# A change to a kernel

A Trainium2 kernel in raw Bass. Each change is traced through the code before it is run; then its result is given, and at the end why.

## The inputs

From the reference program:

~~~python
D_MODEL = 1024
BATCH = 1
SEQ = 256
DEPTH = 1
DEC_BATCH = 8
DEC_SEQ = 1
PAST_LEN = 2048
PAGE_SIZE = 128
A_GROUPS = ((128, 1), (512, 4), (2048, 16))
N_A_GROUPS = len(A_GROUPS)
A_HEADS = 8
A_HEAD_DIM = 64
A_ROT_DIM = A_HEAD_DIM // 4
A_BAND = 128
A_SCALE = A_HEAD_DIM ** -0.5
ROPE_THETA = 500000.0
R_HEADS = 4
R_QK_DIM = D_MODEL // R_HEADS
R_V_DIM = 2 * R_QK_DIM
R_CHUNK = 128
R_THETA = 10000.0
D_FF = ((8 * D_MODEL // 3 + 127) // 128) * 128
EPS = 1e-6
NEG = -1e30
A_QKV_W = N_A_GROUPS * A_HEADS * A_HEAD_DIM
R_QK_W = R_HEADS * R_QK_DIM
R_V_W = R_HEADS * R_V_DIM
SPLIT_SIZES = (A_QKV_W, A_QKV_W, A_QKV_W, R_QK_W, R_QK_W, R_V_W, R_V_W, D_MODEL, D_MODEL)
SPLIT_POINTS = tuple(sum(SPLIT_SIZES[:i + 1]) for i in range(len(SPLIT_SIZES) - 1))
D_IN = sum(SPLIT_SIZES)
kernel_name = 'hybrid_dilated_retention_macaron_step'
_drawn_inputs = setup_inputs
def setup_inputs(seed: int = 0) -> dict:
    key = jax.random.key(seed)
    ks = jax.random.split(key, 19)
    f32 = jnp.float32
    def nrm(k, shape, scale):
        return jax.random.normal(k, shape, f32) * scale
    def gain(k, n):
        return 1.0 + 0.05 * jax.random.normal(k, (DEPTH, n), f32)
    kv_tail = (2, A_HEADS, A_HEAD_DIM)
    return {
        'x_prompt': nrm(ks[0], (BATCH, SEQ, D_MODEL), 1.0),
        'x_sample': nrm(ks[1], (DEC_BATCH, DEC_SEQ, D_MODEL), 1.0),
        'cache_kv_a0': nrm(ks[2], (DEPTH, DEC_BATCH, min(A_GROUPS[0][0], PAST_LEN)) + kv_tail, 1.0),
        'cache_kv_a1': nrm(ks[3], (DEPTH, DEC_BATCH, min(A_GROUPS[1][0], PAST_LEN)) + kv_tail, 1.0),
        'cache_kv_a2': nrm(ks[4], (DEPTH, DEC_BATCH, min(A_GROUPS[2][0], PAST_LEN)) + kv_tail, 1.0),
        'state_ret': nrm(ks[5], (DEPTH, DEC_BATCH, R_HEADS, R_QK_DIM, R_V_DIM), 0.5),
        'ffn1_norm': gain(ks[6], D_MODEL),
        'ffn1_in': nrm(ks[7], (DEPTH, D_MODEL, 2 * D_FF), D_MODEL ** -0.5),
        'ffn1_out': nrm(ks[8], (DEPTH, D_FF, D_MODEL), D_FF ** -0.5),
        'mix_norm': gain(ks[9], D_MODEL),
        'w_in': nrm(ks[10], (DEPTH, D_MODEL, D_IN), D_MODEL ** -0.5),
        'a_q_norm': gain(ks[11], A_HEAD_DIM),
        'a_k_norm': gain(ks[12], A_HEAD_DIM),
        'w_pa': nrm(ks[13], (DEPTH, A_HEADS * A_HEAD_DIM, D_MODEL), (A_HEADS * A_HEAD_DIM) ** -0.5),
        'w_pb': nrm(ks[14], (DEPTH, R_V_W, D_MODEL), R_V_W ** -0.5),
        'w_o': nrm(ks[15], (DEPTH, D_MODEL, D_MODEL), D_MODEL ** -0.5),
        'ffn2_norm': gain(ks[16], D_MODEL),
        'ffn2_in': nrm(ks[17], (DEPTH, D_MODEL, 2 * D_FF), D_MODEL ** -0.5),
        'ffn2_out': nrm(ks[18], (DEPTH, D_FF, D_MODEL), D_FF ** -0.5),
    }
def setup_inputs(seed=0):
    import zlib
    import numpy as np
    out = dict(_drawn_inputs(seed))
    spreads = {}
    factors = {'a_q_norm': 8.0, 'ffn2_norm': 3.014}
    for name, (base, spread) in spreads.items():
        noise = np.random.default_rng([zlib.crc32(name.encode()), seed]).standard_normal(out[name].shape)
        drawn = base * np.exp(spread * noise) if base else spread * noise
        out[name] = jnp.asarray(drawn.astype(out[name].dtype))
    for name, factor in factors.items():
        out[name] = (out[name] * factor).astype(out[name].dtype)
    return out
~~~

## The kernel

This version passes the check below. Parts that the changes do not touch are left out, as marked.

~~~python
from contextlib import ExitStack
import numpy as np
import concourse.bass as bass
from concourse import mybir
F32 = mybir.dt.float32
F32R = mybir.dt.float32r
ALU = mybir.AluOpType
ACT = mybir.ActivationFunctionType
AX = mybir.AxisListType
P = 128
D = 1024
KD = D // P
S = 256
B = 8
# ... lines 15 to 23 left out
RH, RQ, RV = 4, 256, 512
# ... lines 25 to 113 left out
def trunk_step(nc, xT, tables, gains, w16, w11, cache0, cache1, cache2, state_in,
               yT, kT_out, v_out, ret_out, kv0_out, kv1_out, kv2_out, state_out):
    caches, kv_outs = (cache0, cache1, cache2), (kv0_out, kv1_out, kv2_out)
    with ExitStack() as ctx:
# ... lines 118 to 234 left out
        qk_sq_done, qk_ms_psum, qk_rms_done, qk_rinv_done = (
            sem("qk_sq_done"), sem("qk_ms_psum"), sem("qk_rms_done"), sem("qk_rinv_done"))
# ... lines 237 to 242 left out
        os_psum, os_out = sem("os_psum"), sem("os_out")
# ... lines 244 to 272 left out
        def load_half(act, q, j, it=0):
# ... lines 274 to 277 left out
        def hi_half(act, q, j, it=0):
# ... lines 279 to 283 left out
        def lo_half(dve, q, j, it=0):
# ... lines 285 to 288 left out
        def act_ahead(act, q, j, it=0):
# ... lines 290 to 296 left out
        def dve_ahead(dve, q, j, it=0):
# ... lines 298 to 304 left out
        def pe_wait_half(pe, q, j, it=0):
            pe.wait_ge(lo_done, 4 * q + j + 1 + 4 * it)
        def pe_wait_acc(pe, ph, local, keep, it=0):
# ... lines 308 to 315 left out
        def pe_wide_half(pe, ph, qq, j, it=0, wait_x=None, between=None):
# ... lines 317 to 325 left out
        def pe_fo_quad(pe, ph, m, bank, it=0):
# ... lines 327 to 336 left out
        def dve_sum_square(dve, r, m, it=0):
# ... lines 338 to 343 left out
        def act_square(act, r, m, it=0):
# ... lines 345 to 377 left out
        def act_fi_quad(act, ph, qq, it=0):
# ... lines 379 to 388 left out
        def dve_fi_quad(dve, ph, qq, it=0):
# ... lines 390 to 401 left out
        def pool_fi_quad(pool, ph, qq, it=0):
# ... lines 403 to 413 left out
        def act_fo_quad(act, ph, m, it=0, norm=None):
# ... lines 415 to 421 left out
        def dve_add_x(dve, ph, m, factor, bank, it=0):
# ... lines 423 to 425 left out
        def dve_fo_quad(dve, ph, m, it=0, norm=None):
# ... lines 427 to 526 left out
            if h:
                dve.wait_ge(o_psum, h)
            nc.vector.tensor_tensor(a_dec[:, 0:S], bank4[:, 0:S], decay(h, 0, S), ALU.mult).then_inc(adec_done, 1)
            nc.vector.tensor_tensor(a_dec[:, S:S + P], bank4[:, S:S + P], decay(h, 0, P),
                                    ALU.mult).then_inc(adec_done, 1)
        def pe_ret_o(pe, h):
            pe.wait_ge(adec_done, 2 * h + 2)
            if h:
                pe.wait_ge(snew_out, 2 * h)
            for e in range(4):
                out = aux67[:, e // 2, (e % 2) * S:(e % 2 + 1) * S]
                cols = slice(h * RV + e * P, h * RV + (e + 1) * P)
                nc.tensor.matmul(out, v_ret[:, 0, cols], a_dec[:, 0:S], start=True, stop=False)
                last = nc.tensor.matmul(out[:, P:S], v_ret[:, 1, cols], a_dec[:, S:S + P], start=False, stop=True)
            last.then_inc(o_psum, 1)
        def act_ret_o(act, h):
            act.wait_ge(o_psum, h + 1)
            if h:
                act.wait_ge(ob_done, h)
            src = aux67[:].rearrange("p c (e f) -> p (c e) f", e=2)
            nc.scalar.activation(o_ret[:], src, ACT.Copy).then_inc(o_out, 1)
            nc.scalar.activation(o_sq[:], src, ACT.Square).then_inc(osq_done, 1)
        def dve_ret_sum(dve, h):
            dve.wait_ge(osq_done, h + 1)
            if h:
                dve.wait_ge(oms_psum, h)
            nc.vector.tensor_reduce(o_sum[:], o_sq[:].rearrange("p e f -> p f e"), AX.X, ALU.add).then_inc(osum_done, 1)
        def pe_ret_sum(pe, h):
            pe.wait_ge(osum_done, h + 1)
            pe.wait_ge(kdec_done, 2 * h + 2)
            nc.tensor.matmul(bank5[:, 0:S], ones, o_sum[:], start=True, stop=True).then_inc(oms_psum, 1)
        def act_ret_rms(act, h):
            act.wait_ge(oms_psum, h + 1)
            if h:
                act.wait_ge(ob_done, h)
            nc.scalar.activation(o_rms[:], bank5[:, 0:S], ACT.Sqrt, bias=eps, scale=1.0 / RV).then_inc(orms_done, 1)
        def dve_ret_norm(dve, ph, h):
            dve.wait_ge(orms_done, h + 1)
            nc.vector.reciprocal(o_rms[:], o_rms[:]).then_inc(orinv_done, 1)
            dve.wait_ge(orinv_done, h + 1)
            nc.vector.tensor_tensor(o_ret[:], o_ret[:], o_rms[:].unsqueeze(1).to_broadcast([P, 4, S]),
                                    ALU.mult).then_inc(on_done, 1)
            dve.wait_ge(on_done, h + 1)
            dve.wait_ge(out_of["dve"], ph.out0 + 4 * h + 4)
            nc.vector.tensor_tensor(ob[:, 4 * h:4 * h + 4, 0:S], ob[:, 4 * h:4 * h + 4, 0:S], o_ret[:],
                                    ALU.mult).then_inc(ob_done, 1)
        def pe_ret_state(pe, h):
            pe.wait_ge(kdec_done, 2 * h + 2)
            pe.wait_ge(osq_done, h + 1)
            for p in range(2):
                for c in range(2):
                    last = nc.tensor.matmul(aux67[:, p], k_dec[:, c, p * P:(p + 1) * P],
                                            v_ret[:, c, h * RV:(h + 1) * RV], start=c == 0, stop=c == 1)
            last.then_inc(snew_psum, 1)
        def act_ret_state(act, h):
            act.wait_ge(snew_psum, h + 1)
            if h:
                act.wait_ge(ret_stored, 16 * h)
            for p in range(2):
                nc.scalar.activation(s_new[:, p], aux67[:, p], ACT.Copy).then_inc(snew_out, 1)
        def act_gr_tile(act, ph, t):
            act.wait_ge(pe_half, 4 * ph.q0 + t + 1)
            if t >= 2:
                act.wait_ge(out_of["dve"], ph.out0 + t - 1)
            nc.scalar.activation(sig[:, t % 2], acc[t % 4][:, 0:T], ACT.Sigmoid).then_inc(sig_done, 1)
        def dve_gr_tile(dve, ph, t):
            dve.wait_ge(sig_done, t + 1)
            nc.vector.tensor_tensor(ob[:, t], sig[:, t % 2], acc[t % 4][:, 0:T], ALU.mult).then_inc(out_of["dve"], 1)
        def qk_tile(t, it):
            return qk[:, t] if not moving(it) else qk[:, bass.ds(t + 4 * it, 1)].squeeze(1)
        def act_qk_evac(act, ph, qq, j, it=0):
            t = 4 * qq + j
            act.wait_ge(pe_half, 4 * ph.q0 + t + 1 + 4 * it)
            if t >= 2:
                act.wait_ge(qk_ms_psum, t - 1 + 4 * it)
            nc.scalar.activation(qk_sq[:, j % 2], acc[j][:, 0:T], ACT.Square).then_inc(qk_sq_done, 1)
            col = 3 * KD + (0 if t < AT else 1)
            nc.scalar.activation(qk_tile(t, it), acc[j][:, 0:T], ACT.Copy,
                                 scale=gain[:, col:col + 1]).then_inc(out_of["act"], 1)
        def pe_qk_ms(pe, t, it=0):
# ... lines 607 to 614 stand in the diff
                             start=True, stop=True).then_inc(qk_ms_psum, 1)
        def act_qk_rms(act, quad, it=0):
            act.wait_ge(qk_ms_psum, 4 * quad + 4 + 4 * it)
            if quad:
                act.wait_ge(qk_rinv_done, quad + it)
            nc.scalar.activation(qk_rms[:], bank7[:, 128:128 + T], ACT.Sqrt, bias=eps,
                                 scale=1.0 / AE).then_inc(qk_rms_done, 1)
        def dve_qk_rinv(dve, quad, it=0):
            dve.wait_ge(qk_rms_done, quad + 1 + it)
            if quad:
                dve.wait_ge(qk_spread, 4 * quad + 4 * it)
            nc.vector.reciprocal(qk_rinv[:], qk_rms[:]).then_inc(qk_rinv_done, 1)
        def pe_qk_rot(pe, ph, t, it=0):
            pe.wait_ge(out_of["act"], ph.out0 + t + 1 + 4 * it)
            if t:
                pe.wait_ge(qk_sin, t + 4 * it)
            nc.tensor.matmul(bank4[:, 0:T], turn, qk_tile(t, it), start=True, stop=True).then_inc(qk_rot_psum, 1)
        def pool_qk_rot(pool, ph, t):
            pool.wait_ge(out_of["act"], ph.out0 + t + 1)
            nc.gpsimd.tensor_tensor(rot_c[:, t % 2], qk[:, t], const("cos_a"), ALU.mult).then_inc(qk_cos, 1)
            pool.wait_ge(qk_sin, t + 1)
            pool.wait_ge(qk_cos, t + 1)
            nc.gpsimd.tensor_tensor(qk[:, t], rot_c[:, t % 2], rot_s[:, t % 2], ALU.add).then_inc(qk_turned, 1)
        def dve_qk_sin(dve, t, it=0):
            dve.wait_ge(qk_rot_psum, t + 1 + 4 * it)
            if t >= 2:
                dve.wait_ge(qk_turned, t - 1 + 4 * it)
            nc.vector.tensor_tensor(rot_s[:, t % 2], bank4[:, 0:T], const("sin_a"), ALU.mult).then_inc(qk_sin, 1)
        def pe_qk_spread(pe, t, it=0):
            pe.wait_ge(qk_rinv_done, t // 4 + 1 + it)
            if t:
                pe.wait_ge(qk_done, t + 4 * it)
            j = t % 4
            rows = slice(32 * j, 32 * j + 32)
            nc.tensor.matmul(bank5[:, 0:T], const("spread")[rows], qk_rinv[rows], start=True, stop=True).then_inc(qk_spread, 1)
        def dve_qk_norm(dve, t, it=0):
            dve.wait_ge(qk_spread, t + 1 + 4 * it)
            dve.wait_ge(qk_turned, t + 1 + 4 * it)
            nc.vector.tensor_tensor(qk_tile(t, it), qk_tile(t, it), bank5[:, 0:T], ALU.mult).then_inc(qk_done, 1)
        def sp_state_load(sp, b, h, it=0):
            src = state_in[bass.ds(b + it, 1), h].squeeze(0) if moving(it) else state_in[b + it, h]
            src = src.rearrange("(p r) e -> p (r e)", r=2)
            if b:
                sp.wait_ge(state_stored[h], 16 * b + 16 * it)
            sp.dma_start(state[:, h], src).then_inc(state_in_sem[h], 16)
        def sp_state_store(sp, b, h, it=0):
            sp.wait_ge(os_psum, 4 * b + h + 1 + 4 * it)
            dst = state_out[b + it, h] if not moving(it) else state_out[bass.ds(b + it, 1), h].squeeze(0)
            sp.dma_start(dst.rearrange("(p r) e -> p (r e)", r=2), state[:, h]).then_inc(state_stored[h], 16)
        def act_pick(act, b, it=0):
            if b:
                act.wait_ge(vb_psum, RH * b + RH * it)
            nc.scalar.activation(picked[0:PICK], pick[0:PICK, bass.ds(b + it, 1)] if moving(it) else
                                 pick[0:PICK, b:b + 1], ACT.Copy).then_inc(picked_done, 1)
        def pe_state_v(pe, b, h, it=0):
            s = 4 * b + h
            pe.wait_ge(picked_done, b + 1 + it)
            if s:
                pe.wait_ge(state_new, 2 * s + 8 * it)
            nc.tensor.matmul(bank6[:, :], picked[0:PICK, 0:1].to_broadcast([PICK, P]),
                             vr_hl[0:PICK, h * RV:(h + 1) * RV], start=True, stop=True).then_inc(vb_psum, 1)
        def act_state(act, b, h, it=0):
            act.wait_ge(state_in_sem[h], 16 * (b + 1) + 16 * it)
            g0 = TABLES["gamma"][0] + h
            nc.scalar.activation(state[:, h], state[:, h], ACT.Copy, scale=tab[:, g0:g0 + 1]).then_inc(state_scaled, 1)
        def dve_state(dve, b, h, it=0):
            s = 4 * b + h
            dve.wait_ge(state_scaled, s + 1 + 4 * it)
            dve.wait_ge(vb_psum, s + 1 + 4 * it)
            for p in range(2):
                half = state[:, h, p * RV:(p + 1) * RV]
                nc.vector.scalar_tensor_tensor(half, bank6[:, :], kr_s[:, 2 * h + p, bass.ds(b + it, 1)] if moving(it) else kr_s[:, 2 * h + p, b:b + 1], half,
                                               ALU.mult, ALU.add).then_inc(state_new, 1)
        def pe_state_o(pe, b, h, it, e):
            s = 4 * b + h
            if e == 0:
                pe.wait_ge(state_new, 2 * s + 2 + 8 * it)
                if s:
                    pe.wait_ge(os_out, s + 4 * it)
            c = 32 * (h % 2) + B * e
            for p in range(2):
                last = nc.tensor.matmul(bank7[:, c:c + B], state[:, h, p * RV + e * P:p * RV + (e + 1) * P],
                                        qr_s[:, 2 * h + p], start=p == 0, stop=p == 1)
            if e == 3:
                last.then_inc(os_psum, 1)
        def act_state_o(act, b, h, it=0):
            s = 4 * b + h
            act.wait_ge(os_psum, s + 1 + 4 * it)
            own = bank7[:, 32 * (h % 2):32 * (h % 2) + 32].rearrange("p (e b) -> p e b", e=4)
            if moving(it):
                src, dst = (v[:, :, bass.ds(b + it, 1)].squeeze(2) for v in (own, o_s[:, 4 * h:4 * h + 4]))
            else:
                src, dst = own[:, :, b], o_s[:, 4 * h:4 * h + 4, b]
            nc.scalar.activation(dst, src, ACT.Copy).then_inc(os_out, 1)
# ... lines 709 to 916 left out
        fi1, fo1, p_qr, p_kr, p_vr, p_gr, p_qk, p_v, p_gb, p_pb, p_ga, p_pa, p_wo, fi2, fo2 = phases
# ... lines 918 to 921 left out
        ATT_AT = 7
# ... lines 923 to 925 left out
        def _(sp):
# ... lines 927 to 936 left out
            for g in (2, 1, 0):
# ... lines 938 to 940 left out
                for a in range(0, n, ROWS):
                    if a + ROWS < n:
                        pieces.append((dst, src, a, ROWS))
# ... lines 944 to 977 left out
            with sp.Fori(0, p_qk.quads) as it:
# ... lines 979 to 981 left out
            for b in range(p_qk.quads, B):
# ... lines 983 to 997 left out
                    sp.wait_ge(pe_half, 4 * q + 2)
                    roll_more(sp, 1)
            paced = 4 * fi2.q0
            while done < len(pieces):
                sp.wait_ge(pe_half, paced)
                roll_more(sp, 1)
                paced += 3
            sp.wait_ge(rolled, 16 * len(pieces))
            sp.wait_ge(qks_out, 6)
            sp.wait_ge(vs_out, AT)
            for g in range(G):
                w = caches[g].shape[1]
                sp.dma_start(kv_outs[g][:, w - 1, 0:AW], k_s[0:B, g * AW:(g + 1) * AW]).then_inc(stored, 16)
                sp.dma_start(kv_outs[g][:, w - 1, AW:2 * AW], v_s[0:B, g * AW:(g + 1) * AW]).then_inc(stored, 16)
            for m in range(KD):
                sp.wait_ge(out_of["dve"], fo2.out0 + m + 1)
                sp.dma_start(yT[:, m], x[:, m]).then_inc(stored, 16)
            sp.wait_ge(stored, 16 * STORES)
            sp.wait_ge(ret_stored, 16 * RH)
        @block.scalar
        def _(act):
            for j in range(4):
                load_half(act, 0, j)
            for m in range(KD):
                if m % (KD // 2) == 0:
                    act.wait_ge(x_in[2 * m // KD], 16)
                act_square(act, 0, m)
            act.wait_ge(const_in, 32)
            for j in range(2):
                hi_half(act, 0, j)
            act_norm(act, 0)
            for j in range(2, 4):
                hi_half(act, 0, j)
            for j in range(3):
                act.wait_ge(lo_done, j + 1)
                load_half(act, 1, j)
            def ffn(fi, fo, norm):
                act_fi_quad(act, fi, 0)
                with act.Fori(0, fi.quads - 3) as it:
                    act_fi_quad(act, fi, 1, it)
                for qq in range(fi.quads - 2, fi.quads):
                    act_fi_quad(act, fi, qq)
                with act.Fori(0, fo.quads // 2 - 1) as it:
                    for m in range(2):
                        act_fo_quad(act, fo, m, 2 * it, norm)
                for m in range(fo.quads - 2, fo.quads):
                    act_fo_quad(act, fo, m, 0, norm)
            ffn(fi1, fo1, 1)
            for which, ph in enumerate((p_qr, p_kr)):
                for qq in range(ph.quads):
                    act_rr_quad(act, ph, qq, which)
            for t in range(16):
                act_ahead(act, p_vr.q0 + t // 4, t % 4)
                act_v_tile(act, p_vr, t)
                if t:
                    act_v_small(act, p_vr, t - 1)
            act_v_small(act, p_vr, 15)
            act.wait_ge(tab_in, 16)
            act.wait_ge(rr_done, 2 * RH)
            act.wait_ge(rr_pool, 6 * RH)
            nc.scalar.activation(qr_s[:], qr[:, :, S:T], ACT.Copy).then_inc(rs_copied, 1)
            nc.scalar.activation(kr_s[:], kr[:, :, S:T], ACT.Copy).then_inc(rs_copied, 1)
            act.wait_ge(cleared, 2)
            act.wait_ge(vrs_out, 16)
            nc.scalar.activation(vr_hl[0:B], vs_ret[0:B], ACT.Copy).then_inc(vr_hi, 1)
            nc.scalar.activation(pick[0:PICK], const("pick", PICK), ACT.Copy).then_inc(pick_done, 1)
            act.wait_ge(pick_done, 1)
            act_pick(act, 0)
            for h in range(RH):
                for j in range(4):
                    if j == 0:
                        act_ret_k(act, h)
                    if j == 1:
                        act_ret_o(act, h)
                    if j == 2:
                        act_ret_state(act, h)
                    if j == 3:
                        act_ret_rms(act, h)
                    act_gr_tile(act, p_gr, 4 * h + j)
                    act_ahead(act, p_gr.q0 + h, j)
            def qk_quad(qq, it=0):
                for j in range(4):
                    t = 4 * qq + j
                    if j == 1 and qq:
                        act_qk_rms(act, qq - 1, it)
                    act_ahead(act, p_qk.q0 + qq, j, it)
                    act_qk_evac(act, p_qk, qq, j, it)
                    act_state(act, qq, j, it)
                    if t >= 2:
                        act_state_o(act, (t - 2) // 4, (t - 2) % 4, it)
                    if j == 0 and qq:
                        act_pick(act, qq, it)
            qk_quad(0)
            with act.Fori(0, AT // 4 - 1) as it:
                qk_quad(1, it)
            with act.Fori(0, AT // 4) as it:
                qk_quad(AT // 4, it)
            act.wait_ge(ret_stored, 16 * RH)
            for t in range(AT):
                s = RH * p_qk.quads + t
                if t == 1:
                    act_qk_rms(act, p_qk.quads - 1)
                act_ahead(act, p_v.q0 + t // 4, t % 4)
                act_v_tile(act, p_v, t)
                if s < B * RH:
                    act_state(act, s // 4, s % 4)
                if s - 2 < B * RH:
                    act_state_o(act, (s - 2) // 4, (s - 2) % 4)
                if s % 4 == 0 and s < B * RH:
                    act_pick(act, s // 4)
                for i in V_TURNED.get(t, ()):
                    act_v_small(act, p_v, i)
                if t == 9:
                    act.wait_ge(os_out, B * RH)
                    nc.scalar.activation(o_s2[:], o_s[:], ACT.Square).then_inc(small_act, 1)
                if t == 10:
                    act.wait_ge(small_pe, 1)
                    nc.scalar.activation(os_sum[:].rearrange("p h b -> p (h b)"), bank4[:, 0:RH * B], ACT.Sqrt,
                                         bias=eps, scale=1.0 / RV).then_inc(small_act, 1)
                for n in QS_TURNED.get(t, ()):
                    act_samples_rows(act, n)
            def split_ob(h):
                nc.scalar.activation(obh[:, 4 * h:4 * h + 4], ob[:, 4 * h:4 * h + 4], ACT.Copy).then_inc(ob_hi, 1)
            act.wait_ge(small_step, 4)
            for h in range(RH):
                act.wait_ge(state_stored[h], 16 * B)
            split_ob(0)
            for t in range(KD):
                if t == 0:
                    act_v_small(act, p_v, AT - 1)
                for i in range(3 * t, 3 * t + 3):
                    if i % 2:
                        act_dec_q(act, i)
                act_ahead(act, p_gb.q0 + t // 4, t % 4)
                if t < 3:
                    split_ob(t + 1)
                act.wait_ge(pe_half, 4 * p_gb.q0 + t + 1)
                act.wait_ge(ob_split, 1 + t // 4)
                nc.scalar.activation(gate_b[:, t], acc[t % 4][:, 0:T], ACT.Sigmoid).then_inc(out_of["act"], 1)
            def att(i):
                if i >= 1:
                    turned_copy(act, i - 1, 0)
                if i < 16:
                    act_exp(act, i)
                    act_prob(act, i)
                if i >= 1:
                    act_pv(act, i - 1)
            def split_oa(n):
                act.wait_ge(att_out, 4 * n + 4)
                nc.scalar.activation(oah[:, n], oa[:, n], ACT.Copy).then_inc(oa_hi, 1)
            for i in range(16):
                if i == 0:
                    act_dec_exp(act)
                if i >= ATT_AT:
                    att(i - ATT_AT)
                act_ahead(act, p_pb.q0 + i // 4, i % 4)
                if i == 1:
                    act_dec_turn(act)
            act.wait_ge(dec_dve, DEC_DVE)
            for t in range(KD):
                att(16 - ATT_AT + t)
                act_ahead(act, p_ga.q0 + t // 4, t % 4)
                act.wait_ge(pe_half, 4 * p_ga.q0 + t + 1)
                nc.scalar.activation(gate_a[:, t], acc[t % 4][:, 0:T], ACT.Sigmoid).then_inc(out_of["act"], 1)
                for n in OA_SPLIT.get(t, ()):
                    split_oa(n)
            for j in range(4):
                for m in (2 * j, 2 * j + 1):
                    act.wait_ge(merge_done, m + 1)
                    nc.scalar.activation(hh[:, m], merge[:, m % 2], ACT.Copy).then_inc(merge_hi, 1)
                act_ahead(act, p_pa.q0, j)
            for m in range(KD):
                act.wait_ge(out_of["dve"], p_wo.out0 + m + 1)
                act_square(act, 2, m)
                if m < 3:
                    act_samples_rows(act, 3 + m)
                if m == KD - 1:
                    act_norm(act, 2)
                act_ahead(act, p_wo.q0 + m // 4, m % 4)
            ffn(fi2, fo2, None)
        @block.vector
        def _(dve):
            for m in range(KD):
                dve_sum_square(dve, 0, m)
            dve.wait_ge(const_in, 32)
            for n in range(2):
                dve.wait_ge(x_in[n], 16)
            lo_half(dve, 0, 0)
            lo_half(dve, 0, 1)
            dve_norm(dve, 0)
            lo_half(dve, 0, 2)
# ... lines 1189 to 1229 left out
            def qk_quad(qq, it=0):
                for j in range(4):
# ... lines 1232 to 1240 left out
                    dve_ahead(dve, p_qk.q0 + qq, j, it)
# ... lines 1242 to 1245 left out
            with dve.Fori(0, p_qk.quads - 2) as it:
                qk_quad(2, it)
            for t in range(AT):
                s = RH * p_qk.quads + t
# ... lines 1250 to 1255 left out
                if t == 1:
                    dve_qk_rinv(dve, p_qk.quads - 1)
# ... lines 1258 to 1326 left out
            for m in range(KD):
                dve.wait_ge(pe_half, 4 * p_wo.q0 + m + 1)
                dve_add_x(dve, p_wo, m, 1.0, m % 4)
                dve_sum_square(dve, 2, m)
                if m == KD - 1:
                    dve_norm(dve, 2)
                dve_ahead(dve, p_wo.q0 + m // 4, m % 4)
            ffn(fi2, fo2, None)
        @block.gpsimd
        def _(pool):
            def ffn(fi):
                with pool.Fori(0, fi.quads) as it:
                    pool_fi_quad(pool, fi, 0, it)
            pool_norm(pool, 0)
            nc.gpsimd.memset(vr_hl[0:PICK].bitcast(F32), 0.0).then_inc(cleared, 1)
            nc.gpsimd.memset(q_hl[0:PICK].bitcast(F32), 0.0).then_inc(cleared, 1)
            ffn(fi1)
            pool_norm(pool, 1)
            pool.wait_ge(tab_in, 16)
            for which, ph in enumerate((p_qr, p_kr)):
                for h in range(RH):
                    turn_head(pool, nc.gpsimd, ph, h, which)
            for t in range(2 * AT):
                pool_qk_rot(pool, p_qk, t)
            def split_ob(h):
                pool.wait_ge(ob_hi, h + 1)
                nc.gpsimd.tensor_tensor(obl[:, 4 * h:4 * h + 4], ob[:, 4 * h:4 * h + 4],
                                        obh[:, 4 * h:4 * h + 4].bitcast(F32), ALU.subtract).then_inc(ob_split, 1)
            for h, items in enumerate(((1,), (3, 5), (7,), range(9, B * G, 2))):
                split_ob(h)
                for i in items:
                    dec_mul(pool, nc.gpsimd, i)
            for m in range(KD):
                pool.wait_ge(merge_hi, m + 1)
                nc.gpsimd.tensor_tensor(hl[:, m], merge[:, m % 2], hh[:, m].bitcast(F32),
                                        ALU.subtract).then_inc(merge_split, 1)
            pool_norm(pool, 2)
            ffn(fi2)
        @block.tensor
        def _(pe):
            def ffn(fi, fo, r):
                pe_enter(pe, fi)
                norm = normed_tile(pe, r)
                pe_wide_first(fi, norm)
                with pe.Fori(0, fi.quads - 1) as it:
                    for j in range(4):
                        pe_wide_half(pe, fi, 1, j, it)
                with pe.Fori(0, fo.quads // 2) as it:
                    for m in range(2):
                        pe_fo_quad(pe, fo, m, m, 2 * it)
            def pe_wide_first(ph, norm):
                for j in range(4):
                    pe_wide_half(pe, ph, 0, j, 0, norm if j == 0 else None)
            pe.wait_ge(const_in, 32)
            pe_norm(pe, 0)
            ffn(fi1, fo1, 0)
            pe_norm(pe, 1)
            for ph in (p_qr, p_kr):
                pe_enter(pe, ph)
                for qq in range(ph.quads):
                    for j in range(4):
                        pe_wide_half(pe, ph, qq, j, 0, normed_tile(pe, 1) if ph is p_qr and qq == 0 and j == 0 else None)
            pe.wait_ge(tab_in, 16)
            for t in range(16):
                pe_wide_half(pe, p_vr, t // 4, t % 4, between={7: [lambda: pe_v_tile(pe, p_vr, t - 1)]} if t else None)
            pe_enter(pe, p_gr)
            pe.wait_ge(rr_done, 2 * RH)
            pe.wait_ge(rr_pool, 6 * RH)
            def ret_a(h):
                if h == 0:
                    pe.wait_ge(vr_out, 16)
                    pe.wait_ge(vrs_out, 16)
                pe_ret_a(pe, h)
            for h in range(RH):
                pe_wide_half(pe, p_gr, h, 0, between={2: [lambda: pe_v_tile(pe, p_vr, 15)] if h == 0 else [],
                                                      6: [lambda: ret_a(h)]})
                pe_wide_half(pe, p_gr, h, 1, between={4: [lambda: pe_ret_o(pe, h)]})
                pe_wide_half(pe, p_gr, h, 2, between={5: [lambda: pe_ret_state(pe, h)]})
                pe_wide_half(pe, p_gr, h, 3, between={4: [lambda: pe_ret_sum(pe, h)]})
            pe_enter(pe, p_qk)
# ... lines 1407 to 1425 stand in the diff
                pe.wait_ge(adec_done, 2 * RH)
                pe.wait_ge(snew_out, 2 * RH)
                pe.wait_ge(vr_lo, 1)
            def qk_quad(qq, it=0):
                for j in range(4):
                    steps = slot_steps(4 * qq + j, it)
                    if 4 * qq + j == 1:
                        steps[0].insert(0, bank_waits)
                    pe_wide_half(pe, p_qk, qq, j, it, between=steps)
            qk_quad(0)
            qk_quad(1)
            with pe.Fori(0, p_qk.quads - 2) as it:
                qk_quad(2, it)
            pe_enter(pe, p_v)
            def v_tile(i):
                if i == 0:
                    pe.wait_ge(qk_sin, 2 * AT)
                    pe.wait_ge(qk_done, 2 * AT)
                if i == AT - 2:
                    pe.wait_ge(small_act, 2)
                pe_v_tile(pe, p_v, i)
            def small_sum():
                pe.wait_ge(small_step, 1)
                pe.wait_ge(v_out_sem, AT - 3)
                pe.wait_ge(vs_out, AT - 3)
                nc.tensor.matmul(bank4[:, 0:RH * B], ones, os_sum[:].rearrange("p h b -> p (h b)"), start=True,
                                 stop=True).then_inc(small_pe, 1)
            def q_rows(n):
                if n == 0:
                    pe.wait_ge(os_out, B * RH)
                pe_samples_rows(pe, n)
            for t in range(AT):
                steps = slot_steps(RH * p_qk.quads + t)
                for k, i in zip((6, 7), V_TURNED.get(t, ())):
                    steps[k].append(lambda i=i: v_tile(i))
                for k, n in zip((3, 5), QS_TURNED.get(t, ())):
                    steps[k].append(lambda n=n: q_rows(n))
                if t == 10:
                    steps[7].append(small_sum)
                pe_wide_half(pe, p_v, t // 4, t % 4, between=steps)
            def first_key():
                pe_v_tile(pe, p_v, AT - 1)
                pe.wait_ge(qks_out, 3)
                pe.wait_ge(qs_lo, 3)
                pe_dec_q(pe, 0)
            for t in range(KD):
                steps = {k: [lambda i=3 * t + n: pe_dec_q(pe, i)] for n, k in enumerate((2, 4, 7))}
                if t == 0:
                    steps[2] = [first_key]
                pe_wide_half(pe, p_gb, t // 4, t % 4, between=steps)
            pe_enter(pe, p_pb)
            pe.wait_ge(ob_split, RH)
            def att_steps(i):
                steps = {k: [] for k in range(KD)}
                if i < 16:
                    steps[0].append(lambda: pe_scores(pe, i))
                if i == 1:
                    steps[3].append(lambda: pe.wait_ge(dec_dve, DEC_DVE))
                if i >= 1:
                    steps[3].append(lambda: pe_turn(pe, i - 1))
                    steps[7].append(lambda: pe_pv(pe, i - 1))
                return steps
            for i in range(16):
                m = i // 2
                pe_wait_half(pe, p_pb.q0 + i // 4, i % 4)
                if i % 2 == 0:
                    pe_wait_acc(pe, p_pb, m, 4)
                steps = att_steps(i - ATT_AT) if i >= ATT_AT else {k: [] for k in range(KD)}
                if i == 0:
                    steps[5].append(lambda: pe_dec_scores(pe))
                if i == 1:
                    steps[7].append(lambda: pe_dec_turn(pe))
                if i == 2:
                    steps[3].append(lambda: pe_dec_own(pe))
                for n, v in enumerate(DEC_V.get(i, ())):
                    steps[4 + n if i == 2 else (1, 3, 4, 6, 7)[n]].append(lambda v=v: pe_dec_v(pe, v))
                for t in range(8):
                    for step in steps[t]:
                        step()
                    k = 8 * (i % 2) + t
# ... lines 1506 to 1557 left out
def kernel(**inputs):
# ... lines 1559 to 1582 left out
    for g, (window, _) in enumerate(GROUPS):
        keep = min(window, S)
        prompt.append(np.stack([k[S - keep:, g], v[S - keep:, g]], axis=1)[None, None])
    sample = [r[f"kv{g}_out"].reshape(i[f"cache_kv_a{g}"].shape) for g in range(G)]
    return (y[None, :S], y[S:, None], *prompt, r["ret_out"][None, None], *sample, r["state_out"][None])
~~~

## The check

Each version is built for the chip and then run in the instruction-level simulator with its race detector on. The run must end, and the outputs must be finite and agree with the reference within bounds. A version can fail by a data race, a semaphore race, a deadlock, NaN or inf, wrong values, a read of memory that it has not written, or a refusal by the build. The simulator fills memory that was never written with NaN and refuses most reads of bytes that still belong to an earlier tile. The race detector takes semaphore waits and drains, with what follows from them, as order. Queue order serves between TensorE's matmuls and transposes, except in the row-tile case below; on another engine it does not order a compute instruction's write after an earlier compute instruction's read, whatever the distance. It also counts as data races, when nothing orders them, two engines on one PSUM bank and 32-partition quadrant, reads included; two matmuls from different row tiles of one tiling mode into one bank and quadrant; and two Pool instructions in which different Q7 cores both read or both write the same 16 partitions, the cores being counted from each operand's start partition. A wait on an engine's compute instruction covers its earlier compute instructions. Most reads of SBUF or PSUM bytes last written under another tensor's name are refused, padding included.

## Change 1, to the kernel above

~~~diff
--- before.py
+++ after.py
@@ -607,8 +607,8 @@
             pe.wait_ge(qk_sq_done, t + 1 + 4 * it)
             if t >= 4 and t % 4 == 0:
                 pe.wait_ge(qk_rms_done, t // 4 + it)
-            if t:
-                pe.wait_ge(os_out, t + 4 * it)
+            if t < B * RH:
+                pe.wait_ge(os_out, t + 1 + 4 * it)
             j = t % 4
             nc.tensor.matmul(bank7[32 * j:32 * j + 32, 128:128 + T],
                              blocks[:, 0:P:4], qk_sq[:, t % 2],
@@ -1407,19 +1407,20 @@
             def slot_steps(t, it=0):
                 steps = {k: [] for k in range(KD)}
                 last_q = 2 * AT
+                if t >= 2 and t - 2 < B * RH:
+                    if t % 4 == 2 and t >= 6 and t - 3 < last_q:
+                        steps[0].append(lambda: pe.wait_ge(qk_rms_done, t // 4 + it))
+                    for e in range(4):
+                        steps[0].append(lambda e=e: pe_state_o(pe, (t - 2) // 4, (t - 2) % 4, it, e))
                 if t >= 1 and t - 1 < B * RH:
                     steps[0].append(lambda: pe_state_v(pe, (t - 1) // 4, (t - 1) % 4, it))
                 if t >= 2 and t - 2 < last_q:
-                    steps[1].append(lambda: pe_qk_ms(pe, t - 2, it))
-                    steps[2].append(lambda: pe_qk_rot(pe, p_qk, t - 2, it))
+                    steps[0].append(lambda: pe_qk_rot(pe, p_qk, t - 2, it))
                 spreads = QK_LAST.get(t - last_q, ()) if t >= last_q else (t - 6,) if t >= 6 else ()
-                for k, i in zip((3, 6), spreads):
+                for k, i in zip((0, 6), spreads):
                     steps[k].append(lambda i=i: pe_qk_spread(pe, i, it))
-                if t >= 2 and t - 2 < B * RH:
-                    if t % 4 == 1 and t - 2 < last_q:
-                        steps[4].append(lambda: pe.wait_ge(qk_rms_done, t // 4 + it))
-                    for k, e in ((4, 0), (5, 1), (6, 2), (7, 3)):
-                        steps[k].append(lambda e=e: pe_state_o(pe, (t - 2) // 4, (t - 2) % 4, it, e))
+                if t >= 2 and t - 2 < last_q:
+                    steps[0].append(lambda: pe_qk_ms(pe, t - 2, it))
                 return steps
             def bank_waits():
                 pe.wait_ge(orms_done, RH)
~~~

### Trace

1. The diff, hunk by hunk.
   - Hunk 1, `pe_qk_ms`: the wait on `os_out` goes from `>= t` (skipped at t = 0) to `>= t + 1` (for t < 32). The matmul writes `bank7` columns 128 onward, on partitions 32j to 32j+31, and raises `qk_ms_psum`.
   - Hunk 2, first half, `slot_steps`: `pe_state_o` (`bank7` columns 0 to 63) moves from steps 4 to 7 to the head of step 0. The `qk_rms_done` wait moves with it, from slots t % 4 == 1 to slots t % 4 == 2 with t >= 6.
   - `pe_state_v` (`bank6`) stays in step 0, now after `pe_state_o`. `pe_qk_rot` (`bank4`) moves from step 2 to step 0, and the first spread (`bank5`) from step 3 to step 0.
   - Hunk 2, last lines: `pe_qk_ms(t - 2)` moves from step 1 to the end of step 0.

2. Constants. `SPLIT_SIZES` gives A_QKV_W = 3·8·64 = 1536, that is 12 tiles of 128 for q and 12 for k. This fits `qk_sin` reaching `2 * AT`, so AT = 12 and `last_q` = 24. B·RH = 32. The calls of `pe_qk_ms` run over t = 0 to 23, so the new condition `t < B * RH` always holds and the call for tile 0 now waits too, for `os_out >= 1`.

3. Slots 0 and 1 on the tensor queue. Slot 0 has no steps. In slot 1, step 0 holds only `pe_state_v` for state 0, as t − 2 is negative. `steps[0].insert(0, bank_waits)` still puts the waits for earlier users of the banks ahead of it. `pe_state_v(0,0)` needs `picked_done >= 1`, which comes from `act_pick(act, 0)` before the quad. Nothing stops here.

4. Slot 2, step 0, in the new order:
   - `pe_state_o` for state 0, e = 0 to 3, waits `state_new >= 2`. These two increments come from `dve_state` on state 0, fed by `vb_psum >= 1` (slot 1) and `state_scaled >= 1` (ACT slot 0). Its `if s:` skips the `os_out` wait. It ends with `os_psum` = 1.
   - `pe_state_v` for state 1 waits `state_new >= 2` and is met by the same increments.
   - `pe_qk_rot` for tile 0 waits on `out_of["act"]` for the evacuation of tile 0, done in ACT slot 0.
   - `pe_qk_ms` for tile 0 waits `qk_sq_done >= 1` (ACT slot 0), then `os_out >= 1`.

   Who raises `os_out` to 1?

5. Among the printed lines only `act_state_o` does: `nc.scalar.activation(dst, src, ACT.Copy).then_inc(os_out, 1)`. The count agrees: 32 states give 32 increments, and both `act.wait_ge(os_out, B * RH)` and `q_rows` expect 32. State 0 is copied where `t >= 2`, by `act_state_o(act, (t - 2) // 4, (t - 2) % 4, it)`, so in ACT slot 2.

6. ACT slot 2 by hand, with qq = 0, j = 2: `act_ahead`, then `act_qk_evac(act, p_qk, 0, 2)`, then `act_state` for state 2, then `act_state_o` for state 0. The evacuation comes first on that queue. It waits `pe_half >= 4 * ph.q0 + 3`, and because t >= 2 it also has `act.wait_ge(qk_ms_psum, t - 1 + 4 * it)`, that is `qk_ms_psum >= 1`. ACT takes its instructions strictly in order, as the Trainium skill's PSUM page states of the ScalarE queue, so the copy of state 0 cannot pass this wait.

7. What raises `qk_ms_psum` to 1? The first increment is the matmul of `pe_qk_ms(pe, 0)`, at the end of slot 2's step 0. This is the very instruction held behind `os_out >= 1`. The cycle is therefore: PE waits for `os_out` = 1; ACT, holding the only copy that gives it, waits for `qk_ms_psum` = 1; only PE's held matmul gives that. No schedule can break it, since both waits are in static code (`qk_quad(0)`, it = 0).

8. Does another ACT slot supply the copy earlier? Slots 0 and 1 skip `act_state_o` because t < 2. The later copies, in slots from 3 on and in the `range(AT)` loop, come after. Could the tensor engine pass its own wait? Its reorder window only pulls LDWEIGHTS ahead; matmuls keep program order. A second edge closes the same loop: `pe_half >= 4·q0 + 3` appears to need half 2 finished, while its remaining steps sit behind the blocked wait. The body of `pe_wide_half` is left out, so this edge is only supporting; the `qk_ms_psum` cycle stands without it.

9. Was the old count free of this? Before the change, tile 0's matmul in slot 2 had no `os_out` wait, and tile 1 in slot 3 waited for `os_out >= 1`, from ACT slot 2. In slot 2 the evacuation then needed only tile 0's matmul, which was free. The wait always looked one ACT slot back; the change makes it look at the current one. A middle trip shows the same: slot 10 holds tile 8 on `os_out >= 9`, given in ACT slot 10 after `qk_ms_psum >= 9`, which is tile 8 itself.

10. Remaining places, briefly.
    - The moved rms wait: in slot 6 it asks `qk_rms_done >= 1`, which ACT gives in slot 5 once `qk_ms_psum >= 4`. Tile 3's matmul is in slot 5, so this wait would be satisfiable.
    - Slot 5's `pe_state_o` loses its rms wait, while `act_qk_rms` may read `bank7` in ACT slot 5. Tile 3's matmul is now the last `bank7` write of PE slot 5, after that `pe_state_o`, and ACT waits `qk_ms_psum >= 4` before reading. The next `bank7` write, in slot 6, waits for the rms. That order closes the bank conflict.
    - Spread for tile 0 in slot 6 waits `qk_rinv_done >= 1`; the DVE call that raises it for quad 0 is left out.
    - Operands, shapes and engines are unchanged, so the build has no new operand to refuse.

11. Weighing: before slot 2 nothing differs, and the state read in slot 2 is ordered by `state_new`. The first fault met, on every schedule, is the stop at tile 0's sum of squares: PE on `os_out >= 1`, ACT on `qk_ms_psum >= 1`. No output from this phase would be written. The forecast is a deadlock.

Verdict before the run: it deadlocks (chance of passing: 2 in 100).

### Result

The version deadlocked.

~~~text
DeadlockException: Deadlock detected!
simulate(): machine quiescent with 42 timeline(s) still parked — deadlock:
  core 0 I-1445: parked on SemWait { wait: SyncWait { sync_type: semaphore, id: 110, ant_name: Some("pe_half"), wait_mode: sem_ge_imm, wait_value: Some(127), wait_reg: None }, receive_overhead_ns: 8 }
  core 0 I-3443: parked on SemWait { wait: SyncWait { sync_type: semaphore, id: 108, ant_name: Some("hi_done"), wait_mode: sem_ge_imm, wait_value: Some(131), wait_reg: None }, receive_overhead_ns: 7 }
  core 0 I-4552: parked on SemWait { wait: SyncWait { sync_type: semaphore, id: 157, ant_name: Some("qk_sin"), wait_mode: sem_ge_imm, wait_value: Some(2), wait_reg: None }, receive_overhead_ns: 8 }
  core 0 I-6746: parked on SemWait { wait: SyncWait { sync_type: semaphore, id: 176, ant_name: Some("os_out"), wait_mode: sem_ge_imm, wait_value: Some(1), wait_reg: None }, receive_overhead_ns: 29 }
[cut]
~~~

## Trying a fix

Steps 5 to 7 found this fault: `os_out` 1 is PE's wait; `pe_half` 127, likely ACT's in `act_ahead`, is step 8's edge. The list is cut. A repair must put each `act_state_o` ahead of `act_qk_rms`, `act_ahead` and the evacuation, in the `range(AT)` loop too.

~~~diff
--- before.py
+++ after.py
@@ -1079,4 +1079,6 @@
                 for j in range(4):
                     t = 4 * qq + j
+                    if t >= 2:
+                        act_state_o(act, (t - 2) // 4, (t - 2) % 4, it)
                     if j == 1 and qq:
                         act_qk_rms(act, qq - 1, it)
@@ -1084,6 +1086,4 @@
                     act_qk_evac(act, p_qk, qq, j, it)
                     act_state(act, qq, j, it)
-                    if t >= 2:
-                        act_state_o(act, (t - 2) // 4, (t - 2) % 4, it)
                     if j == 0 and qq:
                         act_pick(act, qq, it)
@@ -1096,4 +1096,6 @@
             for t in range(AT):
                 s = RH * p_qk.quads + t
+                if s - 2 < B * RH:
+                    act_state_o(act, (s - 2) // 4, (s - 2) % 4)
                 if t == 1:
                     act_qk_rms(act, p_qk.quads - 1)
@@ -1102,6 +1104,4 @@
                 if s < B * RH:
                     act_state(act, s // 4, s % 4)
-                if s - 2 < B * RH:
-                    act_state_o(act, (s - 2) // 4, (s - 2) % 4)
                 if s % 4 == 0 and s < B * RH:
                     act_pick(act, s // 4)
~~~

In slot t the copy of state t - 2 needs only `os_psum`, raised before the held matmul; `os_out` then reaches t - 1, and `qk_ms_psum` and `pe_half` follow. Slot 5 is covered because the copy also precedes `act_qk_rms`. `bank7` stays ordered by `os_out` and `qk_rms_done`, and the 32 copies stay 32. The left-out Vector order is the main risk, yet `pe_state_v` already asked for the same `state_new` counts in step 0, so passing is likely. Chance of passing: 85 in 100.

The patched version passed the check.

The run bears out the forecast: the patch cures the cycle and keeps the change; it was not run on a chip. `act_ahead` now stands behind `os_psum`. "must put each" is too strong: `pe_qk_ms` ends in slot 25, so later copies could have stayed. "already asked for the same" fails in slot 33, which has no `pe_state_v`. The left-out Vector lines and the left-out body of `act_ahead` were guessed at; the `range(AT)` hunks were not tested alone.

## Why change 1 failed

A wait stands only if its increment's engine can reach that instruction without anything the waiter still holds back. This follows from the code's waits plus the strict FIFO that the Trainium skill's PSUM page gives for ScalarE. The initial kernel asked `os_out >= t`: nothing for tile 0, and one ACT slot back afterwards. A chip would hang as well (not run).

The trace in hindsight. The forecast was right, and the cause is the real one: step 4 asked who raises `os_out` to 1, and steps 5 to 7 closed the cycle.

Step 11's "ACT on `qk_ms_psum >= 1`" is likely false, as is step 7's "waits for `qk_ms_psum` = 1". ACT meets a `pe_half` wait first, and the message shows 127 parked. Step 8 had that edge but called it "only supporting". It rested there on the left-out body of `pe_wide_half`, and the result supports it. Step 9's "needed only tile 0's matmul" is false: the evacuation also waits for `pe_half`.

Recounted and right: tile 8 in slot 10 on `os_out >= 9`; tile 3 in slot 5; the count 1 of the rms wait in slot 6. But step 10's "so this wait would be satisfiable" is false: tile 3's matmul waits for `os_out >= 4`, and under change 1 the copy that gives it stands in ACT slot 5 behind the `act_qk_rms` that waits for that matmul. Step 11's "No output from this phase would be written" is unsupported: `os_psum` reached 1 before the held matmul, `sp_state_store` waits for no more than that for state 0, and the SP lines around it are left out. The spread doubt in step 10 rested on left-out DVE lines; the patched version keeps the spread where the change put it and passes.

To carry over. When a wait is added, raised or moved earlier, find which slot and position of the other engine's in-order queue gives the increment, then check every wait ahead of it there for one that the blocked engine must still satisfy, directly or through a third engine.
